# A change to a kernel

A Trainium2 kernel in Tile. Each change is traced through the code before it is run; then its result is given, and at the end why.

## The inputs

From the reference program:

~~~python
D_MODEL = 2048
BATCH = 1
SEQ = 256
DEPTH = 2
HEAD_DIM = 64
MIX_WIDTH = D_MODEL
A_WIDTH = MIX_WIDTH // 2
A_HEADS = A_WIDTH // HEAD_DIM
A_KV_HEADS = A_HEADS // 4
WINDOW = 128
B_WIDTH = MIX_WIDTH - A_WIDTH
POOL_WINDOWS = (2, 4, 8, 16)
POOL_GROUPS = len(POOL_WINDOWS)
POOL_GW = B_WIDTH // POOL_GROUPS
C_WIDTH = MIX_WIDTH // 2
C_HEADS = 4
C_DV = C_WIDTH // C_HEADS
C_DQK = C_DV // 2
C_CONV = 4
C_CHUNK = 64
FORGET_BIAS = 3.0
D_WIDTH = MIX_WIDTH - C_WIDTH
D_HEADS = D_WIDTH // HEAD_DIM
D_KV_HEADS = D_HEADS // 4
MOBA_BLOCK = 256
MOBA_TOPK = 3
MOBA_QCHUNK = 32
D_FF = 5632
FFN_CONV = 3
NORM_EPS = 1e-6
NEG_INF = -1e30
EVEN_IN = A_WIDTH + 2 * A_KV_HEADS * HEAD_DIM + B_WIDTH
ODD_IN = 2 * C_HEADS * C_DQK + 2 * C_WIDTH + 2 * C_HEADS + D_WIDTH + 2 * D_KV_HEADS * HEAD_DIM
N_EVEN = (DEPTH + 1) // 2
N_ODD = DEPTH // 2
kernel_name = 'hybrid_swa_pool_mlstm_moba_block'
_drawn_inputs = setup_inputs
def setup_inputs(seed: int = 0) -> dict:
    key = jax.random.key(seed)
    ks = jax.random.split(key, 25)
    D = D_MODEL
    def nrm(k, shape, s):
        return s * jax.random.normal(k, shape, jnp.float32)
    def gain(k, shape):
        return 1.0 + nrm(k, shape, 0.05)
    return {
        'x': nrm(ks[0], (BATCH, SEQ, D), 1.0),
        'c': nrm(ks[1], (BATCH, D), 1.0),
        'ada_w': nrm(ks[2], (DEPTH, D, 6 * D), D ** -0.5),
        'ada_b': nrm(ks[3], (DEPTH, 6 * D), 0.02),
        'norm_mix_pre': gain(ks[4], (DEPTH, D)),
        'norm_mix_post': gain(ks[5], (DEPTH, D)),
        'norm_ffn_pre': gain(ks[6], (DEPTH, D)),
        'norm_ffn_post': gain(ks[7], (DEPTH, D)),
        'ffn_w_up': nrm(ks[8], (DEPTH, D, 2 * D_FF), D ** -0.5),
        'ffn_conv_w': nrm(ks[9], (DEPTH, FFN_CONV, D_FF), FFN_CONV ** -0.5),
        'ffn_conv_b': nrm(ks[10], (DEPTH, D_FF), 0.02),
        'ffn_w_down': nrm(ks[11], (DEPTH, D_FF, D), D_FF ** -0.5),
        'ev_w_in': nrm(ks[12], (N_EVEN, D, EVEN_IN), D ** -0.5),
        'ev_w_out': nrm(ks[13], (N_EVEN, MIX_WIDTH, D), MIX_WIDTH ** -0.5),
        'ev_sinks': nrm(ks[14], (N_EVEN, A_HEADS), 1.0),
        'ev_pool_w': nrm(ks[15], (N_EVEN, POOL_GROUPS, POOL_GW, POOL_GW), POOL_GW ** -0.5),
        'ev_pool_b': nrm(ks[16], (N_EVEN, POOL_GROUPS, POOL_GW), 0.02),
        'ev_pool_scale': gain(ks[17], (N_EVEN, B_WIDTH)),
        'od_w_in': nrm(ks[18], (N_ODD, D, ODD_IN), D ** -0.5),
        'od_w_out': nrm(ks[19], (N_ODD, MIX_WIDTH, D), MIX_WIDTH ** -0.5),
        'od_conv_w': nrm(ks[20], (N_ODD, C_CONV, 2 * C_HEADS * C_DQK), C_CONV ** -0.5),
        'od_conv_b': nrm(ks[21], (N_ODD, 2 * C_HEADS * C_DQK), 0.02),
        'od_gate_b': jnp.concatenate([nrm(ks[22], (N_ODD, C_HEADS), 0.1),
                                      FORGET_BIAS + nrm(ks[23], (N_ODD, C_HEADS), 0.1)], axis=-1),
        'od_mh_norm': gain(ks[24], (N_ODD, C_WIDTH)),
    }
def setup_inputs(seed=0):
    import zlib
    import numpy as np
    out = dict(_drawn_inputs(seed))
    spreads = {}
    factors = {'ffn_conv_b': 6.084, 'ev_pool_b': 5.836, 'od_conv_b': 8.0, 'od_mh_norm': 13.896}
    for name, (base, spread) in spreads.items():
        noise = np.random.default_rng([zlib.crc32(name.encode()), seed]).standard_normal(out[name].shape)
        drawn = base * np.exp(spread * noise) if base else spread * noise
        out[name] = __import__('jax').numpy.asarray(drawn.astype(out[name].dtype))
    for name, factor in factors.items():
        out[name] = (out[name] * factor).astype(out[name].dtype)
    return out
~~~

## The kernel

This version passes the check below.

~~~python
from contextlib import ExitStack
import numpy as np
import concourse.bass as bass
import concourse.tile as tile
from concourse import mybir
from concourse._compat import with_exitstack
F32 = mybir.dt.float32
F32R = mybir.dt.float32r
AF = mybir.ActivationFunctionType
OP = mybir.AluOpType
AX = mybir.AxisListType
PSUM = bass.MemoryType.PSUM
D = 2048
T = 256
NK = D // 128
FF = 5632
NF = FF // 128
EPS = 1e-6
FAR = -2.6e32
FF_CHUNKS = ((0, 12), (12, 12), (24, 12), (36, 8))
SLOTS = (3, 2)
EARLY = (3, 5, 7, 9, 10)
ATAG = "aw"
GR = 37
N0 = 12
N1 = 24
ADA_0 = 48
ADA_FIRST = 1.0
PACE_0 = (2.7, 2.7, 1, 1, 0.5)
ADA_PACE = (0.8, 0.5, 0.3)
SH_M, SC_M, GT_M, SH_F, SC_F, GT_F = range(6)
PE_Q = 0
DVE_ADA = ([(0, s, b) for b in range(4 * PE_Q, NK) for s in (SC_F, SH_F)] + [(0, GT_F, b) for b in range(NK)]
           + [(1, s, b) for s in (SC_M, SH_M, GT_M, SC_F, SH_F, GT_F) for b in range(NK)])
PAIRS = [(8 * t + j, 8 * t + 4 + j) for t in range(2) for j in range(4)]
HEADS = np.array([64 * h + e for pr in PAIRS for h in pr for e in range(64)])
def cols(v):
    return v.reshape(-1, 128).T
def w_tiles(w):
    k, m = w.shape
    return w.reshape(k // 128, 128, m // 128, 128).transpose(2, 1, 0, 3)
def w_halves(w):
    k, m = w.shape
    return w.reshape(2, 8, 128, m // 256, 256).transpose(3, 0, 2, 1, 4).reshape(-1, 128, 8, 256)
def w_quarters(w):
    k, m = w.shape
    w = w.reshape(4, 4, 128, m // 512, 4, 128).transpose(0, 3, 2, 4, 1, 5)
    return w.reshape(4, m // 512, 128, 16, 128)
def w_moving(w):
    k, m = w.shape
    return w.reshape(k // 512, 4, 128, m // 512, 512).transpose(3, 0, 2, 1, 4)
def ada_quarters(sc, sh):
    w = np.stack([sc.reshape(D, 4, 4, 4, 32), sh.reshape(D, 4, 4, 4, 32)], axis=4)
    w = w.transpose(1, 0, 3, 4, 2, 5).reshape(4, 8, 2, 128, 1024)
    return w.transpose(0, 1, 3, 2, 4)
class Smalls:
    def __init__(self):
        self.at, self.n = {}, 0
    def add(self, name, n):
        self.at[name] = (self.n, n)
        self.n += n
SM = Smalls()
for l in range(2):
    SM.add(f"ada_b{l}", 96)
    for nm in ("norm_mix_pre", "norm_mix_post", "norm_ffn_pre", "norm_ffn_post"):
        SM.add(f"{nm}{l}", NK)
    SM.add(f"ffn_w{l}", 3 * NF)
    SM.add(f"ffn_b{l}", NF)
SM.add("pool_b", 8)
SM.add("pool_scale", 8)
SM.add("sinks", 16)
SM.add("od_w", 32)
SM.add("od_b", 8)
SM.add("mh", 8)
SM.add("gate_b", 2)
def lay_out(i):
    f = lambda n: np.asarray(i[n])
    a = {}
    a["x"] = f("x")[0]
    c = f("c")[0]
    a["c_col"] = cols(c)
    a["c_row"] = c[None]
    aw = f("ada_w")
    sec = lambda l, s: aw[l][:, s * D:(s + 1) * D]
    a["ada_m"] = ada_quarters(sec(0, SC_M), sec(0, SH_M))
    a["ada_f"] = ada_quarters(sec(0, SC_F), sec(0, SH_F))
    a["ada_g"] = sec(0, GT_M).reshape(D, NK, 4, 32).transpose(0, 2, 1, 3).reshape(NK, 128, D)
    a["ada_dve"] = np.stack([sec(l, s)[:, 128 * b:128 * b + 128].T for l, s, b in DVE_ADA])
    ev = f("ev_w_in")[0]
    a["ev_first"] = w_quarters(np.concatenate([ev[:, 1024:1280], ev[:, :1024][:, HEADS], ev[:, 1536:1792]], axis=1))
    a["ev_v"] = w_halves(ev[:, 1280:1536])
    a["ev_p"] = w_tiles(ev[:, 1792:])
    wo = f("ev_w_out")[0]
    a["ev_out"] = w_moving(np.concatenate([wo[:1024][HEADS], wo[1024:]]))
    a["pool_w"] = f("ev_pool_w")[0].reshape(4, 2, 128, 256).transpose(2, 0, 1, 3)
    od = f("od_w_in")[0]
    a["od_qk"] = w_tiles(od[:, :1024])
    a["od_v"] = w_halves(od[:, 1024:2048])
    a["od_o"] = w_tiles(od[:, 2048:3072])
    g = od[:, 3072:3080]
    z = np.zeros((D, 28), g.dtype)
    a["od_g"] = np.concatenate([g[:, :4], z, g[:, 4:]], axis=1).reshape(NK, 128, 36).transpose(1, 0, 2)
    q = od[:, 3080:4104][:, HEADS]
    a["od_first"] = w_quarters(np.concatenate([od[:, 4104:4360], q[:, :256]], axis=1))
    a["od_q"] = w_tiles(q[:, 256:])
    a["od_vd"] = w_halves(od[:, 4360:4616])
    wo = f("od_w_out")[0]
    a["od_out"] = w_moving(np.concatenate([wo[1024:][HEADS], wo[:1024]]))
    up, dn = f("ffn_w_up"), f("ffn_w_down")
    for l, n in ((0, N1), (1, 4)):
        pairs = up[l].reshape(D, 2, NF, 128)[:, ::-1, :n // 2].transpose(0, 2, 1, 3).reshape(D, 128 * n)
        a[f"up_first{l}"] = w_quarters(pairs)
    a["up"] = np.stack([w_tiles(up[l]) for l in range(2)])
    a["down"] = np.stack([w_moving(dn[l]) for l in range(2)])
    sm = np.zeros((128, SM.n), np.float32)
    def put(name, v):
        o, n = SM.at[name]
        sm[:, o:o + n] = v
    for l in range(2):
        put(f"ada_b{l}", cols(f("ada_b")[l]))
        for nm in ("norm_mix_pre", "norm_mix_post", "norm_ffn_pre", "norm_ffn_post"):
            put(f"{nm}{l}", cols(f(nm)[l]))
        put(f"ffn_w{l}", np.concatenate([cols(f("ffn_conv_w")[l][j]) for j in range(3)], axis=1))
        put(f"ffn_b{l}", cols(f("ffn_conv_b")[l]))
    put("pool_b", cols(f("ev_pool_b")[0].reshape(-1)))
    put("pool_scale", cols(f("ev_pool_scale")[0]))
    put("sinks", np.broadcast_to(f("ev_sinks")[0], (128, 16)))
    put("od_w", np.concatenate([cols(f("od_conv_w")[0][j]) for j in range(4)], axis=1))
    put("od_b", cols(f("od_conv_b")[0]))
    put("mh", cols(f("od_mh_norm")[0]))
    gb = np.zeros((128, 2), np.float32)
    gb[0:4, 0] = f("od_gate_b")[0][:4]
    gb[0:4, 1] = f("od_gate_b")[0][4:]
    put("gate_b", gb)
    a["smalls"] = sm
    return {k: np.ascontiguousarray(v) for k, v in a.items()}
@with_exitstack
def trunk(ctx: ExitStack, tc: tile.TileContext, A, out):
    nc = tc.nc
    const = ctx.enter_context(tc.tile_pool(name="const", bufs=1))
    wst = ctx.enter_context(tc.tile_pool(name="wst", bufs=4))
    whp = ctx.enter_context(tc.tile_pool(name="whp", bufs=6))
    wlp = ctx.enter_context(tc.tile_pool(name="wlp", bufs=5))
    gr = ctx.enter_context(tc.tile_pool(name="gr", bufs=GR))
    sml = ctx.enter_context(tc.tile_pool(name="sml", bufs=4))
    pp = ctx.enter_context(tc.tile_pool(name="pp", bufs=8, space=PSUM))
    ALL = slice(None)
    def granule(dt=F32, shape=(128, 2, T)):
        return gr.tile(list(shape), dt, name="g", tag="g")
    def half(name, dt=F32):
        return sml.tile([128, T], dt, name=name, tag="t", bufs=4)
    def bank(shape):
        return pp.tile(list(shape), F32, name="ps", tag="ps")
    smalls = const.tile([128, SM.n], F32, name="smalls")
    c_col = const.tile([128, NK], F32, name="c_col")
    c_rep = const.tile([128, NK, 32], F32, name="c_rep")
    c_row = const.tile([128, D], F32, name="c_row")
    X = [const.tile([128, D], F32, name=f"x{t}") for t in range(2)]
    nc.sync.dma_start(c_col, A["c_col"])
    nc.scalar.activation(c_col, c_col, AF.Silu)
    nc.vector.tensor_copy(c_rep, c_col[:, :, None].to_broadcast([128, NK, 32]))
    def x_part(t, c):
        return X[t][:, 512 * c:512 * c + 512]
    def sm(name, j=None, n=1):
        o, w = SM.at[name]
        return smalls[:, o:o + w] if j is None else smalls[:, o + j:o + j + n]
    ones = const.tile([128, 128], F32, name="ones")
    nc.vector.memset(ones, 1.0)
    ones_r = const.tile([128, 128], F32R, name="ones_r")
    nc.vector.tensor_copy(ones_r, ones)
    ident = const.tile([128, 128], F32, name="ident")
    nc.gpsimd.affine_select(ident, ones, pattern=[[-1, 128]], compare_op=OP.is_equal, fill=0.0,
                            base=0, channel_multiplier=1)
    eps = const.tile([128, 1], F32, name="eps")
    nc.vector.memset(eps, EPS)
    dist = const.tile([128, 384], F32, name="dist")
    def distances(windowed):
        for q0, cs in ((0, slice(0, 128)), (128, slice(128, 384))):
            n = cs.stop - cs.start
            d = dist[:, cs]
            nc.gpsimd.iota(d, pattern=[[1, n]], base=-q0, channel_multiplier=-1, allow_small_or_imprecise_dtypes=True)
            nc.gpsimd.affine_select(d, d, pattern=[[-1, n]], compare_op=OP.is_ge, fill=FAR,
                                    base=q0, channel_multiplier=1)
            if windowed and q0:
                nc.gpsimd.affine_select(d, d, pattern=[[1, n]], compare_op=OP.is_gt, fill=FAR,
                                        base=128 - q0, channel_multiplier=-1)
        return dist
    after = const.tile([128, T], F32, name="after")
    nc.gpsimd.memset(after, 0.0)
    nc.gpsimd.affine_select(after, after, pattern=[[1, T]], compare_op=OP.is_ge, fill=-1e32,
                            base=0, channel_multiplier=-1)
    class Behind:
        gen, pace, due, count, fillers = iter(()), 0.0, 0.0, 0, []
        marks, marked = (), 0
        def push(self):
            with ExitStack() as after_norm:
                if self.marked > 0:
                    self.marked -= 1
                    for ins in self.marks:
                        after_norm.enter_context(tc.issue_after(ins))
                next(self.gen, None)
            self.count += 1
        def step(self):
            self.due += self.pace
            while self.due >= 1:
                self.due -= 1
                self.push()
            for f in list(self.fillers):
                if next(f, 1) == 1:
                    self.fillers.remove(f)
        def fill(self, f):
            self.fillers.append(f)
            return f
        def drain(self, *fs):
            for f in fs:
                for _ in f:
                    pass
                if f in self.fillers:
                    self.fillers.remove(f)
        def finish(self):
            for _ in self.gen:
                pass
    behind = Behind()
    def load(src, shape=(128, NK, 128), tag="w"):
        w = wst.tile(list(shape), F32, name="w", tag=tag, bufs=SLOTS[tag == "a"])
        nc.sync.dma_start(w, src)
        return w
    def split(src, hi, lo):
        nc.scalar.activation(hi, src, AF.Copy)
        nc.vector.tensor_tensor(lo, src, hi.bitcast(F32), op=OP.subtract)
    def load_split(src, shape=(128, NK, 128)):
        w = load(src, shape)
        n = shape[1]
        parts = []
        for i in range(2):
            a, b = (n // 2) * i, n if i else n // 2
            hi = whp.tile([128, b - a, shape[2]], F32R, name="whi", tag="whi")
            lo = wlp.tile([128, b - a, shape[2]], F32R, name="wlo", tag="wlo")
            split(w[:, a:b, :], hi, lo)
            parts.append((hi, lo))
        behind.step()
        def at(i):
            hi, lo = parts[i // (n // 2) if i < n else 1]
            i %= n // 2
            return hi[:, i, :], lo[:, i, :]
        return at
    def mm3(ps, lhs, rhs, first, last, **kw):
        (lh, ll), (rh, rl) = lhs, rhs
        nc.tensor.matmul(ps, lh, rh, start=first, stop=False, **kw)
        nc.tensor.matmul(ps, lh, rl, start=False, stop=False, **kw)
        nc.tensor.matmul(ps, ll, rh, start=False, stop=last, **kw)
    def products(srcs, act, nk=NK):
        W = [load_split(s, (128, nk, 128)) for s in srcs]
        PS = [bank((128, T)) for _ in srcs]
        for k in range(nk):
            for w, ps in zip(W, PS):
                mm3(ps, w(k), act(k), k == 0, k == nk - 1)
        return PS
    def first_products(name, norm, between, pre=()):
        groups = A[name].shape[1]
        acc = [bank((128, 2, T)) for _ in range(2 * groups)]
        PS = [acc[m // 2][:, m % 2, :] for m in range(4 * groups)]
        for q in range(4):
            norm.scale(slice(4 * q, 4 * q + 4))
            for k in range(4 * q, 4 * q + 4):
                norm.tile(k)
            with ExitStack() as behind_norm:
                if q == 0:
                    for ins in norm.marks:
                        behind_norm.enter_context(tc.issue_after(ins))
                W = list(pre) if q == 0 else []
                W += [load_split(A[name][q, g]) for g in range(len(W), groups)]
                for g in range(groups):
                    for k in range(4):
                        for m in range(4):
                            mm3(PS[4 * g + m], W[g](4 * m + k), norm.tile(4 * q + k),
                                q + k == 0 and m % 2 == 0, q == 3 and k == 3, skip_group_check=True)
                        between(q, 4 * g + k)
        return PS
    def first_halves(name, norm, between, pre, done):
        groups = A[name].shape[1] // 2
        n = 4 * groups
        def banks():
            acc = [bank((128, 2, T)) for _ in range(n // 2)]
            return acc, [acc[m // 2][:, m % 2, :] for m in range(n)]
        def part(PS, g, q, last, W=None):
            W = W or load_split(A[name][q, g])
            for k in range(4):
                for m in range(4):
                    mm3(PS[4 * (g % groups) + m], W(4 * m + k), norm.tile(4 * q + k),
                        q + k == 0 and m % 2 == 0, k == 3 and q == last, skip_group_check=True)
        def quarter(q):
            norm.scale(slice(4 * q, 4 * q + 4))
            for k in range(4 * q, 4 * q + 4):
                norm.tile(k)
        acc, PS = banks()
        for q in range(2):
            quarter(q)
            with ExitStack() as behind_norm:
                if q == 0:
                    for ins in norm.marks:
                        behind_norm.enter_context(tc.issue_after(ins))
                for g in range(groups):
                    part(PS, g, q, 1, pre[g] if q == 0 and g < len(pre) else None)
                    between()
        held = []
        for a in acc:
            h = granule()
            nc.scalar.activation(h, a, AF.Copy)
            held += [h[:, 0, :], h[:, 1, :]]
        acc, PS = banks()
        for q in range(4):
            if q > 1:
                quarter(q)
            for g in range(groups):
                part(PS, groups + g, q, 3)
                between()
        out = {}
        for m in range(n):
            out[n + m] = PS[m]
        yield out
        for g in range(groups):
            acc = [bank((128, 2, T)) for _ in range(2)]
            PS = {4 * g + m: acc[m // 2][:, m % 2, :] for m in range(4)}
            W = [load_split(A[name][q, g]) for q in (2, 3)]
            for q in (2, 3):
                for k in range(4):
                    for m in range(4):
                        mm3(PS[4 * g + m], W[q - 2](4 * m + k), norm.tile(4 * q + k),
                            q + k == 2 and m % 2 == 0, q == 3 and k == 3, skip_group_check=True)
            for m in PS:
                nc.vector.tensor_tensor(held[m], PS[m], held[m], op=OP.add)
            yield {m: held[m] for m in PS}
    def product(src, act):
        return products([src], act)[0]
    def drain(g):
        for _ in g:
            pass
    def tok(a, t):
        return tuple(p[:, 128 * t:128 * t + 128] for p in a)
    def product_tok(srcs, act, dst):
        ps = [bank((128, 256)) for _ in range(2)]
        for h, src in enumerate(srcs):
            w = load_split(src, (128, 8, 256))
            for k in range(8):
                for t in range(2):
                    mm3(ps[t], tok(act(8 * h + k), t), w(k), h + k == 0, h == 1 and k == 7)
        for t in range(2):
            nc.scalar.activation(dst[:, t, :], ps[t], AF.Copy)
    mod = {(l, s): const.tile([128, NK], F32, name=f"mod{l}{s}") for l in range(2) for s in range(6)}
    ada_b = lambda l, s: sm(f"ada_b{l}", s * NK, NK)
    def ada_pair(name, q, sc, sh):
        ps = bank((128, 8, 32))
        for k2 in range(8):
            w = load(A[name][q, k2], (128, 2, 1024), ATAG[k2 % 2] if sc == SC_M else "a")
            for r in range(2):
                k = 2 * k2 + r
                for j in range(4):
                    nc.tensor.matmul(ps[32 * j:32 * j + 32], c_rep[:, k, :], w[:, r, 256 * j:256 * j + 256],
                                     start=k == 0, stop=k == NK - 1, tile_position=(0, 32 * j))
            if k2 < 7:
                yield
        tr = sml.tile([128, 8, 32], F32, name="tr", tag="t", bufs=4)
        nc.vector.transpose(tr.rearrange("p a b -> p (a b)"), ps.rearrange("p a b -> p (a b)"))
        c = slice(4 * q, 4 * q + 4)
        for s, a in ((sc, 0), (sh, 4)):
            nc.vector.tensor_tensor(mod[0, s][:, c], tr[:, a:a + 4, 0], ada_b(0, s)[:, c], op=OP.add)
        yield
    def ada_gate():
        ps = bank((128, 512))
        for k in range(NK):
            w = load(A["ada_g"][k], (128, 1, D), "a")
            for j in range(4):
                nc.tensor.matmul(ps[32 * j:32 * j + 32, :], c_rep[:, k, :], w[:, 0, 512 * j:512 * j + 512],
                                 start=k == 0, stop=k == NK - 1, tile_position=(0, 32 * j))
            if k < NK - 1:
                yield
        for i in range(2):
            c = slice(8 * i, 8 * i + 8)
            tr = sml.tile([128, 8, 32], F32, name="tr", tag="t", bufs=4)
            nc.vector.transpose(tr.rearrange("p a b -> p (a b)"), ps[:, 256 * i:256 * i + 256])
            nc.vector.tensor_tensor(mod[0, GT_M][:, c], tr[:, :, 0], ada_b(0, GT_M)[:, c], op=OP.add)
        yield
    def ada_rows(n0, n1):
        for n in range(n0, n1):
            l, s, b = DVE_ADA[n]
            m = mod[l, s][:, b:b + 1]
            w = load(A["ada_dve"][n], (128, 1, D), "a")[:, 0, :]
            nc.vector.scalar_tensor_tensor(w, w, 1.0, c_row, op0=OP.mult, op1=OP.mult, accum_out=m)
            nc.vector.tensor_tensor(m, m, ada_b(l, s)[:, b:b + 1], op=OP.add)
            yield
    def rstd2(ss):
        st = sml.tile([128, 2, 2], F32, name="r2", tag="r2", bufs=3)
        m, r = st[:, 0, :], st[:, 1, :]
        nc.vector.tensor_reduce(m, ss, axis=AX.X, op=OP.add)
        root = nc.scalar.activation(m, m, AF.Sqrt, bias=eps, scale=1.0 / D)
        nc.vector.reciprocal(r, m)
        return r, root
    def sums():
        return sml.tile([128, 2, 4], F32, name="ss", tag="ss", bufs=4)
    def square_sum(src, acc):
        nc.scalar.activation(granule(shape=(128, 512)), src, AF.Square, accum_out=acc)
    class Norm:
        def __init__(self, ss, l, sc, sh, gain):
            r, root = rstd2(ss)
            self.diag = []
            for t in range(2):
                d = sml.tile([128, 128], F32, name="diag", tag="diag", bufs=2)
                last = nc.vector.tensor_scalar(d, ident, r[:, t:t + 1], None, op0=OP.mult)
                self.diag.append(d)
            self.marks = [root.ins, last.ins]
            behind.marks, behind.marked = self.marks, 4
            self.s = sml.tile([128, NK], F32, name="s", tag="s", bufs=2)
            self.sc, self.b, self.gain = mod[l, sc], mod[l, sh], sm(gain)
            self.H = {}
        def scale(self, c):
            nc.vector.scalar_tensor_tensor(self.s[:, c], self.sc[:, c], 1.0, self.gain[:, c], op0=OP.add, op1=OP.mult)
        def tile(self, k):
            if k not in self.H:
                ps = bank((128, T))
                for t in range(2):
                    nc.tensor.matmul(ps[:, 128 * t:128 * t + 128], X[t][:, 128 * k:128 * k + 128], self.diag[t],
                                     start=True, stop=True)
                h = half("h")
                nc.scalar.activation(h, ps, AF.Identity, scale=self.s[:, k:k + 1], bias=self.b[:, k:k + 1])
                g = granule(F32R)
                nc.vector.tensor_copy(g[:, 0, :], h)
                nc.vector.tensor_tensor(g[:, 1, :], h, g[:, 0, :].bitcast(F32), op=OP.subtract)
                self.H[k] = g[:, 0, :], g[:, 1, :]
            return self.H[k]
    def preload_sqrt(src):
        d = sml.tile([128, 1], F32, name="d", tag="d", bufs=1)
        nc.scalar.activation(d, src, AF.Sqrt)
    class Post:
        def __init__(self, l, gt, gain, then):
            self.l, self.gt, self.gain, self.then = l, gt, gain, then
            self.Y = {}
            self.ss = sums()
        def gates(self):
            a = sml.tile([128, NK], F32, name="a", tag="a", bufs=1)
            ar = sml.tile([128, 2, NK], F32R, name="ar", tag="ar", bufs=1)
            nc.vector.tensor_tensor(a, mod[self.l, self.gt], sm(self.gain), op=OP.mult)
            nc.vector.tensor_copy(ar[:, 0, :], a)
            nc.vector.tensor_tensor(ar[:, 1, :], a, ar[:, 0, :].bitcast(F32), op=OP.subtract)
            def diagonals(q):
                dg = []
                for e in range(2):
                    dg.append(granule(F32R, (128, 4, 128)))
                    nc.vector.tensor_tensor(dg[e], ident[:, None, :].to_broadcast([128, 4, 128]),
                                            ar[:, e, 4 * q:4 * q + 4].bitcast(F32)[:, :, None].to_broadcast([128, 4, 128]),
                                            op=OP.mult)
                return dg
            dg = diagonals(0)
            yield
            self.row = []
            for q in range(4):
                ps = bank((128, 512))
                for e in range(2):
                    nc.tensor.matmul(ps, ones_r, dg[e].rearrange("p a b -> p (a b)"), start=e == 0, stop=e == 1)
                if q < 3:
                    dg = diagonals(q + 1)
                self.row.append(granule(shape=(128, 512)))
                nc.scalar.activation(self.row[q], ps, AF.Copy)
                yield
        def take(self, c, PS, first, last):
            for t in range(2):
                ps = PS[t]
                if first:
                    self.Y[c, t] = granule(shape=(128, 512))
                y = self.Y[c, t]
                if first and last:
                    square_sum(ps, self.ss[:, t, c:c + 1])
                    nc.vector.tensor_tensor(y, ps, self.row[c], op=OP.mult)
                elif first:
                    nc.scalar.activation(y, ps, AF.Copy)
                else:
                    nc.vector.tensor_tensor(y, ps, y, op=OP.add)
                    if last:
                        square_sum(y, self.ss[:, t, c:c + 1])
                        nc.vector.tensor_tensor(y, y, self.row[c], op=OP.mult)
        def finish(self, each):
            r, _ = rstd2(self.ss)
            for c in range(4):
                for t in range(2):
                    x = x_part(t, c)
                    nc.vector.scalar_tensor_tensor(x, self.Y[c, t], r[:, t:t + 1], x, op0=OP.mult, op1=OP.add)
                    each(t, c, x)
        def finish_norm(self, *norm):
            ss = sums()
            self.finish(lambda t, c, x: square_sum(x, ss[:, t, c:c + 1]))
            return Norm(ss, *norm)
    def product_rows(srcs, acts, post, c, first, last):
        if last and post.l == 0 and post.gt == GT_M:
            behind.pace = PACE_0[1 + c]
        elif last and c == 3:
            behind.pace = 0
        if last and c == 1:
            post.filler = behind.fill(post.gates())
        ps = [bank((128, 512)) for _ in range(2)]
        n = len(acts)
        for q, src in enumerate(srcs):
            w = load_split(src, (128, 4, 512))
            if last and post.then and c == 3 and 4 * q + 4 == n:
                post.pre = [load_split(A[post.then][0, 0])]
            for k in range(4):
                a = acts[4 * q + k]
                for t in range(2):
                    mm3(ps[t], tok(a, t), w(k), q + k == 0, 4 * q + k == n - 1)
        if not last:
            post.take(c, ps, first, last)
        elif c == 0:
            post.held = ps
        else:
            if c == 1:
                behind.drain(post.filler)
                post.take(0, post.held, first, last)
            post.take(c, ps, first, last)
            if c == 2:
                preload_sqrt(post.ss[:, 0, 0:1])
    def key_halves(PS):
        kz = []
        for ps in PS:
            g = granule()
            nc.gpsimd.memset(g, 0.0)
            for e in range(2):
                nc.scalar.activation(g[64 * e:64 * e + 64, e, :], ps[64 * e:64 * e + 64, :], AF.Copy)
                kz.append(g[:, e, :])
        return kz
    def scores(q, kz, mask, h, sink):
        ps = bank((128, 384))
        nc.tensor.matmul(ps[:, 0:128], q[:, 0:128], kz[:, 0:128], start=True, stop=True)
        nc.tensor.matmul(ps[:, 128:384], q[:, 128:256], kz, start=True, stop=True)
        p = sml.tile([128, 384], F32, name="p", tag="p", bufs=6)
        nc.vector.scalar_tensor_tensor(p, mask, 2.0 ** (-(h + 1) / 2), ps, op0=OP.mult, op1=OP.add)
        st = sml.tile([128, 8], F32, name="st", tag="st", bufs=4)
        nm, den, es, rc = (st[:, 2 * i:2 * i + 2] for i in range(4))
        seg = (slice(0, 128), slice(128, 384))
        for i in range(2):
            nc.vector.reduce_max(nm[:, i:i + 1], p[:, seg[i]], axis=AX.X)
        if sink is None:
            nc.vector.tensor_scalar(nm, nm, -1.0, None, op0=OP.mult)
        else:
            nc.vector.tensor_scalar(nm, nm, sink, -1.0, op0=OP.max, op1=OP.mult)
            nc.scalar.activation(es, nm, AF.Exp, bias=sink)
        for i in range(2):
            nc.scalar.activation(p[:, seg[i]], p[:, seg[i]], AF.Exp, bias=nm[:, i:i + 1],
                                 accum_out=den[:, i:i + 1])
        if sink is not None:
            nc.vector.tensor_tensor(den, den, es, op=OP.add)
        nc.vector.reciprocal(rc, den)
        for i in range(2):
            nc.vector.tensor_scalar(p[:, seg[i]], p[:, seg[i]], rc[:, i:i + 1], None, op0=OP.mult)
        return p
    def attention(Q, kz, v, mask, sinks, mix):
        P = None
        for t in range(len(PAIRS) + 1):
            while len(Q) <= min(t, len(PAIRS) - 1):
                yield
            PT = []
            if t:
                for p in P:
                    ps = bank((128, 384))
                    for i in range(3):
                        nc.tensor.transpose(ps[:, 128 * i:128 * i + 128], p[:, 128 * i:128 * i + 128], ident)
                    PT.append(sml.tile([128, 384], F32, name="pt", tag="p", bufs=6))
                    nc.scalar.activation(PT[-1], ps, AF.Copy)
            if t < len(PAIRS):
                P = [scores(Q[t], kz[h // 4], mask, h, None if sinks is None else sinks(h)) for h in PAIRS[t]]
            if t:
                po = bank((128, T))
                for e, h in enumerate(PAIRS[t - 1]):
                    o = po[64 * e:64 * e + 64]
                    vs = lambda i: v[:, i, 64 * (h // 4):64 * (h // 4) + 64]
                    nc.tensor.matmul(o, vs(0), PT[e][:, 0:256], start=True, stop=False, tile_position=(0, 64 * e))
                    nc.tensor.matmul(o[:, 128:256], vs(1), PT[e][:, 256:384], start=False, stop=True,
                                     tile_position=(0, 64 * e))
                split(po, *mix(t - 1))
            yield
    class Copies:
        def __init__(self):
            self.g, self.e = None, 1
        def new(self):
            self.e ^= 1
            if self.e == 0:
                self.g = granule()
            return self.g[:, self.e, :]
        def copy(self, ps, **kw):
            d = self.new()
            nc.scalar.activation(d, ps, AF.Copy, **kw)
            return d
    def new_mix():
        M = {}
        def mix(k):
            if k not in M:
                g = granule(F32R)
                M[k] = g[:, 0, :], g[:, 1, :]
            return M[k]
        return mix
    def tiles(name):
        a = A[name]
        return [a[i] for i in range(a.shape[0])]
    def project_out(name, mix, post):
        for c in range(4):
            product_rows([A[name][c, q] for q in range(4)], [mix(k) for k in range(NK)], post, c, True, True)
        return post
    def pool_consts():
        t = const.tile([128, 16], F32, name="pos")
        nc.gpsimd.iota(t, pattern=[[1, 16]], base=1, channel_multiplier=0, allow_small_or_imprecise_dtypes=True)
        r = const.tile([128, 4, 16], F32, name="rec")
        for g in range(4):
            nc.vector.tensor_scalar(r[:, g, :], t, float(2 << g), None, op0=OP.min)
        nc.vector.reciprocal(r, r)
        return r
    def pool_tile(g, ps, rec):
        pd = sml.tile([128, 16 + T], F32, name="pd", tag="p", bufs=6)
        nc.gpsimd.memset(pd[:, 0:16], 0.0)
        nc.scalar.activation(pd[:, 16:], ps, AF.Copy)
        s = pd
        for i in range(g + 1):
            n, lag = (2 << i) - 1, 1 << i
            z = sml.tile([128, 16 + T], F32, name="pz", tag="p", bufs=6)
            nc.gpsimd.tensor_tensor(z[:, n:], s[:, n:], s[:, n - lag:16 + T - lag], op=OP.add)
            s = z
        d = half("pdiff")
        nc.vector.scalar_tensor_tensor(d, s[:, 16:], 1.0 / (2 << g), pd[:, 16:], op0=OP.mult, op1=OP.subtract)
        nc.vector.tensor_tensor(d[:, 0:16], s[:, 16:32], rec[:, g, :], op=OP.mult)
        nc.vector.tensor_tensor(d[:, 0:16], d[:, 0:16], pd[:, 16:32], op=OP.subtract)
        return d
    def pool_group(g, ds, pw, mix):
        for m in range(2):
            ps = bank((128, T))
            for k in range(2):
                nc.tensor.matmul(ps, pw[:, g, k, 128 * m:128 * m + 128], ds[k], start=k == 0, stop=k == 1)
            j = 2 * g + m
            y = half("py")
            nc.vector.tensor_scalar(y, ps, sm("pool_b", j), sm("pool_scale", j), op0=OP.add, op1=OP.mult)
            split(y, *mix(8 + j))
    def even_layer():
        quarters = [ada_pair("ada_m", q, SC_M, SH_M) for q in range(4)]
        for _ in range(4):
            next(quarters[0])
        for t in range(2):
            for c in range(4):
                nc.sync.dma_start(x_part(t, c), A["x"][128 * t:128 * t + 128, 512 * c:512 * c + 512])
        nc.sync.dma_start(smalls, A["smalls"])
        ss = sums()
        for t in range(2):
            for c in range(4):
                square_sum(x_part(t, c), ss[:, t, c:c + 1])
        norm = Norm(ss, 0, SC_M, SH_M, "norm_mix_pre0")
        drain(quarters[0])
        def between(q, g):
            if q == 0 and g == 4:
                nc.sync.dma_start(c_row, A["c_row"].to_broadcast([128, D]))
                nc.scalar.activation(c_row, c_row, AF.Silu)
            if q < 3 and g in EARLY:
                next(quarters[q + 1])
            if q < 3 and g == N0 - 1:
                drain(quarters[q + 1])
        PS = first_products("ev_first", norm, between)
        act = norm.tile
        kz = key_halves(PS[0:2])
        Q = Copies()
        Q = [Q.copy(ps, scale=0.125) for ps in PS[2:10]]
        behind.pace = PACE_0[0]
        v = granule()
        product_tok(tiles("ev_v"), act, v)
        rec = pool_consts()
        pw = load(A["pool_w"], (128, 4, 2, 256))
        mix = new_mix()
        att = behind.fill(attention(Q, kz, v, distances(True), lambda h: sm("sinks", h), mix))
        ds = [pool_tile(0, PS[10], rec), pool_tile(0, PS[11], rec)]
        next(att)
        pool_group(0, ds, pw, mix)
        src = tiles("ev_p")
        for g in range(1, 4):
            ds = []
            for e in range(2):
                ps = product(src[2 * g - 2 + e], act)
                ds.append(pool_tile(g, ps, rec))
            pool_group(g, ds, pw, mix)
        post = Post(0, GT_M, "norm_mix_post0", "up_first0")
        behind.drain(att)
        return project_out("ev_out", mix, post)
    def gate_rows(act):
        w = load_split(A["od_g"], (128, NK, 36))
        ps = bank((128, T))
        for k in range(NK):
            mm3(ps[0:36, :], w(k), act(k), k == 0, k == NK - 1)
        raw = granule(shape=(128, T))
        nc.gpsimd.memset(raw, 0.0)
        nc.scalar.activation(raw[0:36, :], ps[0:36, :], AF.Copy)
        return raw
    def gates(raw, res):
        pf = bank((128, T))
        nc.tensor.matmul(pf[0:4, :], ident[:, 32:36], raw, start=True, stop=True)
        fi = granule()
        f, i = fi[0:4, 0, :], fi[0:4, 1, :]
        gb = sm("gate_b")
        nc.vector.tensor_scalar(f, pf[0:4, :], gb[0:4, 1:2], None, op0=OP.add)
        nc.vector.tensor_scalar(i, raw[0:4, :], gb[0:4, 0:1], None, op0=OP.add)
        ea = granule()
        e, lf = ea[0:4, 0, :], ea[0:4, 1, :]
        nc.scalar.activation(e, f, AF.Abs)
        nc.scalar.activation(e, e, AF.Exp, scale=-1.0)
        nc.scalar.activation(e, e, AF.Ln, bias=1.0)
        nc.vector.scalar_tensor_tensor(lf, f, 0.0, e, op0=OP.min, op1=OP.subtract)
        bm = granule()
        zero, b = bm[0:4, 0, :], bm[0:4, 1, :]
        nc.vector.memset(zero, 0.0)
        nc.vector.tensor_tensor_scan(b, lf, zero, 0.0, op0=OP.add, op1=OP.add)
        gm = granule()
        nc.gpsimd.memset(gm, 0.0)
        ib = granule(shape=(128, T))
        nc.gpsimd.memset(ib, 0.0)
        nc.vector.tensor_tensor(ib[0:4, :], i, b, op=OP.subtract)
        nc.vector.tensor_tensor_scan(gm[0:4, 0, :], ib[0:4, :], zero, 0.0, op0=OP.max, op1=OP.max)
        nc.vector.tensor_tensor(gm[0:4, 1, :], b, gm[0:4, 0, :], op=OP.add)
        yield
        yield
        pc = bank((128, 2, 4))
        for t in range(2):
            nc.tensor.matmul(pc[:, t, :], ib[:, 128 * t:128 * t + 128], ident[:, 0:4], start=True, stop=True)
        ibc = sml.tile([128, 2, 4], F32, name="ibc", tag="ibc", bufs=1)
        nc.vector.tensor_copy(ibc, pc)
        res += [gm, ibc]
    def mlstm(QK, V, gates, done):
        W, FL, NUM, SUM = {}, {}, {}, {}
        keep = Copies()
        while len(gates) < 2:
            yield
        gm, ibc = gates
        def weights(h):
            q, k = QK[h], QK[4 + h]
            sel = sml.tile([128, 128], F32, name="sel", tag="t", bufs=4)
            nc.vector.tensor_scalar(sel, ones, ident[:, h:h + 1], None, op0=OP.mult)
            pg = bank((128, 2, T))
            nc.tensor.matmul(pg, sel, gm, start=True, stop=True)
            w = sml.tile([128, 384], F32, name="wd", tag="p", bufs=6)
            nc.vector.scalar_tensor_tensor(w[:, 0:256], pg[:, 0, :], -1.0, after, op0=OP.mult, op1=OP.add)
            nc.vector.scalar_tensor_tensor(w[:, 256:384], pg[:, 0, 128:256], -1.0, after[:, 0:128],
                                           op0=OP.mult, op1=OP.add)
            nc.scalar.activation(w[:, 0:256], w[:, 0:256], AF.Exp, bias=ibc[:, 0, h:h + 1])
            nc.scalar.activation(w[:, 256:384], w[:, 256:384], AF.Exp, bias=ibc[:, 1, h:h + 1])
            FL[h] = half("fl")
            nc.scalar.activation(FL[h], pg[:, 1, :], AF.Exp, scale=-1.0)
            ps = bank((128, 384))
            nc.tensor.matmul(ps[:, 0:256], k[:, 0:128], q, start=True, stop=True)
            nc.tensor.matmul(ps[:, 256:384], k[:, 128:256], q[:, 128:256], start=True, stop=True)
            nc.vector.scalar_tensor_tensor(w, ps, 128.0 ** -0.5, w, op0=OP.mult, op1=OP.mult)
            W[h] = w
        def values(h):
            w, fl = W[h], FL[h]
            pd = bank((128, T))
            nc.tensor.matmul(pd, ones, w[:, 0:256], start=True, stop=False)
            nc.tensor.matmul(pd[:, 128:256], ones, w[:, 256:384], start=False, stop=True)
            den = half("den")
            nc.scalar.activation(den, pd, AF.Abs)
            nc.vector.tensor_tensor(fl, den, fl, op=OP.max)
            nc.vector.reciprocal(fl, fl)
            NUM[h] = granule()
            SUM[h] = granule()
            for m in range(2):
                pn = bank((128, T))
                vs = lambda t: V[h][:, t, 128 * m:128 * m + 128]
                nc.tensor.matmul(pn, vs(0), w[:, 0:256], start=True, stop=False)
                nc.tensor.matmul(pn[:, 128:256], vs(1), w[:, 256:384], start=False, stop=True)
                nc.vector.tensor_tensor(NUM[h][:, m, :], pn, fl, op=OP.mult)
                nc.scalar.activation(SUM[h][:, m, :], NUM[h][:, m, :], AF.Square)
        def squares(h):
            pr = bank((128, T))
            for m in range(2):
                nc.tensor.matmul(pr, ones, SUM[h][:, m, :], start=m == 0, stop=m == 1)
            SUM[h] = keep.copy(pr)
        for i in range(6):
            while len(V) < min(i, 4):
                yield
            if i < 4:
                weights(i)
            if 0 < i < 5:
                values(i - 1)
            if i > 1:
                squares(i - 2)
            yield
        for h in range(4):
            ms = SUM[h]
            nc.scalar.activation(ms, ms, AF.Sqrt, bias=eps, scale=1.0 / 256)
            nc.vector.reciprocal(ms, ms)
            nc.vector.tensor_tensor(NUM[h], NUM[h], ms[:, None, :].to_broadcast([128, 2, T]), op=OP.mult)
            done.append(NUM[h])
            if h % 2:
                yield
    def odd_layer(norm, pre):
        def between(q, g):
            if q == 1:
                behind.pace = ADA_PACE[1]
        PS = first_products("od_first", norm, between, pre)
        act = norm.tile
        kz = key_halves(PS[:2])
        Q = []
        qc = Copies()
        for ps in PS[2:]:
            Q.append(qc.copy(ps, scale=0.125))
        v = granule()
        product_tok(tiles("od_vd"), act, v)
        mix = new_mix()
        att = behind.fill(attention(Q, kz, v, distances(False), None, mix))
        for src in tiles("od_q"):
            Q.append(qc.copy(product(src, act), scale=0.125))
        G = []
        gate = behind.fill(gates(gate_rows(act), G))
        keep = Copies()
        QK = []
        for t, src in enumerate(tiles("od_qk")):
            ps = product(src, act)
            z = keep.new()
            cw = lambda j: sm("od_w", 8 * j + t)
            nc.scalar.activation(z, ps, AF.Identity, scale=cw(3), bias=sm("od_b", t))
            for lag in (1, 2, 3):
                nc.vector.scalar_tensor_tensor(z[:, lag:], ps[:, :T - lag], cw(3 - lag), z[:, lag:],
                                               op0=OP.mult, op1=OP.add)
            QK.append(z)
        behind.drain(gate)
        for z in QK:
            nc.scalar.activation(z, z, AF.Silu)
        src = tiles("od_v")
        C, V = [], []
        mem = behind.fill(mlstm(QK, V, G, C))
        for h in range(4):
            v = granule()
            product_tok(src[2 * h:2 * h + 2], act, v)
            V.append(v)
        behind.drain(att)
        O = Copies()
        os = []
        post = Post(1, GT_M, "norm_mix_post1", "up_first1")
        def finish(t):
            c, o = C[t // 2][:, t % 2, :], os[t]
            nc.vector.scalar_tensor_tensor(c, c, sm("mh", t), o, op0=OP.mult, op1=OP.mult)
            split(c, *mix(8 + t))
        n = 0
        for t, src in enumerate(tiles("od_o")):
            ps = product(src, act)
            os.append(O.new())
            nc.scalar.activation(os[t], ps, AF.Sigmoid)
            while n < t and n // 2 < len(C):
                finish(n)
                n += 1
        behind.drain(mem)
        for t in range(n, 8):
            finish(t)
        return project_out("od_out", mix, post)
    def ffn(l, norm, pre):
        act = norm.tile
        post = Post(l, GT_F, f"norm_ffn_post{l}", None if l else "od_first")
        up = A["up"][l]
        dn = A["down"][l]
        cw = lambda j, t: sm(f"ffn_w{l}", NF * j + t)
        def gated(f, pg, pu):
            z = half("z")
            nc.scalar.activation(z, pg, AF.Identity, scale=cw(2, f), bias=sm(f"ffn_b{l}", f))
            for lag in (1, 2):
                nc.vector.scalar_tensor_tensor(z[:, lag:], pg[:, :T - lag], cw(2 - lag, f), z[:, lag:],
                                               op0=OP.mult, op1=OP.add)
            nc.scalar.activation(z, z, AF.Gelu_apprx_tanh)
            nc.vector.tensor_tensor(z, pu, z, op=OP.mult)
            g = granule(F32R)
            split(z, g[:, 0, :], g[:, 1, :])
            return g[:, 0, :], g[:, 1, :]
        for ci, (f0, n) in enumerate(FF_CHUNKS):
            hid, PS = {}, []
            if ci == 0:
                def between(q, g):
                    if l == 0 and q < 2 and behind.count < ADA_0 and (g % 2 or (q, g) > (1, 8)):
                        behind.push()
                    while (l, q, g) == (0, 1, N0 - 1) and behind.count < ADA_0:
                        behind.push()
                    if q == 2:
                        behind.pace = ADA_PACE[2 * l]
                def behind_half():
                    if behind.count < ADA_0:
                        behind.due += ADA_FIRST
                        while behind.due >= 1:
                            behind.due -= 1
                            behind.push()
                    else:
                        behind.pace = ADA_PACE[0]
                if l == 0:
                    ready = first_halves("up_first0", norm, behind_half, pre, None)
                    for some in ready:
                        for m in sorted(some)[::2]:
                            hid[m // 2] = gated(m // 2, some[m], some[m + 1])
                    behind.pace = ADA_PACE[0]
                else:
                    PS = first_products(f"up_first{l}", norm, between, pre)
            for f in range(f0, f0 + n):
                if f in hid:
                    continue
                if 2 * f < len(PS):
                    pg, pu = PS[2 * f:2 * f + 2]
                else:
                    pg = product(up[NF + f], act)
                    pu = product(up[f], act)
                hid[f] = gated(f, pg, pu)
            hid = [hid[f] for f in range(f0, f0 + n)]
            last = ci == len(FF_CHUNKS) - 1
            for c in range(4):
                product_rows([dn[c, f0 // 4 + q] for q in range(n // 4)], hid, post, c, ci == 0, last)
        return post
    def turns(*gens):
        gens = list(gens)
        while gens:
            for g in list(gens):
                if next(g, 1) == 1:
                    gens.remove(g)
                else:
                    yield
    def chain(*gens):
        for g in gens:
            yield from g
    behind.gen = chain(turns(ada_gate(), chain(*(ada_pair("ada_f", q, SC_F, SH_F) for q in range(PE_Q)), ada_rows(0, NK))),
                       ada_rows(NK, len(DVE_ADA)))
    post = even_layer()
    for l in range(2):
        if l:
            norm = post.finish_norm(1, SC_M, SH_M, "norm_mix_pre1")
            post = odd_layer(norm, post.pre)
        norm = post.finish_norm(l, SC_F, SH_F, f"norm_ffn_pre{l}")
        post = ffn(l, norm, post.pre)
    post.finish(lambda t, c, x: nc.sync.dma_start(out[128 * t:128 * t + 128, 512 * c:512 * c + 512], x))
def kernel(**inputs):
    import concourse.bacc as _bacc
    from concourse.bass_utils import run_bass_kernel_spmd as _run
    nc = _bacc.Bacc("TRN2", target_bir_lowering=False, num_devices=1)
    arrays, aps = {}, {}
    for name, a in lay_out(inputs).items():
        arrays[f"in_{name}_dram"] = a
        aps[name] = nc.dram_tensor(f"in_{name}_dram", a.shape, mybir.dt.from_np(a.dtype), kind="ExternalInput").ap()
    out = nc.dram_tensor("out_0_dram", (T, D), F32, kind="ExternalOutput").ap()
    with tile.TileContext(nc) as tc:
        trunk(tc, aps, out)
    r = _run(nc, [arrays], core_ids=[0])
    return np.asarray(r.results[0]["out_0_dram"])[None]
~~~

## The check

Each version is built for the chip and then run in the instruction-level simulator with its race detector on. The run must end, and the outputs must be finite and agree with the reference within bounds. A version can fail by a data race, a semaphore race, a deadlock, NaN or inf, wrong values, a read of memory that it has not written, or a refusal by the build. The simulator fills memory that was never written with NaN and refuses most reads of bytes that still belong to an earlier tile. Tile gives a tile its slot at its first write; tiles of one tag take their slots in the order in which the code first writes them, while other ready work may be reordered; a deadlock over slots is found when the kernel is built.

## Change 1, to the kernel above

~~~diff
--- before.py
+++ after.py
@@ -26,7 +26,7 @@
 N1 = 24
 ADA_0 = 48
 ADA_FIRST = 1.0
-PACE_0 = (2.7, 2.7, 1, 1, 0.5)
+PACE_0 = (1.5,1.5,1,1,0.5)
 ADA_PACE = (0.8, 0.5, 0.3)
 SH_M, SC_M, GT_M, SH_F, SC_F, GT_F = range(6)
 PE_Q = 0
@@ -918,7 +918,7 @@
     def chain(*gens):
         for g in gens:
             yield from g
-    behind.gen = chain(turns(ada_gate(), chain(*(ada_pair("ada_f", q, SC_F, SH_F) for q in range(PE_Q)), ada_rows(0, NK))),
+    behind.gen = chain(chain(ada_gate(), chain(*(ada_pair("ada_f", q, SC_F, SH_F) for q in range(PE_Q)), ada_rows(0, NK))),
                        ada_rows(NK, len(DVE_ADA)))
     post = even_layer()
     for l in range(2):
~~~

### Trace

1. Hunk 1 lowers `PACE_0` entries 0 and 1 from 2.7 to 1.5. They set how many `behind.push()` calls each `load_split` makes in the first layer's mixer. Hunk 2 replaces `turns` by `chain`: `ada_gate` now runs whole before `ada_rows(0, NK)`. Touched: order of first writes in tag "a" (2 slots), one "ps" bank, two "tr" tiles of tag "t", and the times at which `mod[0, GT_M]`, `mod[0, SC_F]`, `mod[0, SH_F]` and later columns are written.

2. Push numbering. `ada_gate` yields 15 times under `if k < NK - 1` and once at its end: 16 pushes, the last doing the transposes and `mod[0, GT_M]`. With `PE_Q = 0` the inner chain is empty, so push 17 is row 0 and push 17+n is row n. `DVE_ADA` begins SC_F, SH_F per block: block b is rows 2b and 2b+1, so blocks 0..7 end at push 32 and block 15 at push 48. Rows 32..47 are GT_F (push 64).

3. Does the gate finish before `post.gates()` reads it? Pace is 0 through `first_products`. At 1.5: `ev_v` has 2 tiles, `ev_p` has 768/128 = 6, so 8 steps give 12 pushes. `project_out` c=0 has 4 steps, 6 pushes: 18. Push 16 falls in the third step of c=0. The filler is registered at c=1 and first advanced in `step` after that step's push 19. All 16 columns of `mod[0, GT_M]` are written by then; `behind.step` ordering closes this with three pushes in hand.

4. Start of the first FFN. c=1 and c=2 at pace 1 add 8: 26. c=3 at 0.5 has 4 loads plus the `post.pre` load: 2.5. Total 28 pushes, `due` 0.5, so rows 0..11 and blocks 0..5 are written. The old pace gave 42 here, so the margin shrank. `quarter(0)` reads blocks 0..3: covered.

5. Does `quarter(1)` read blocks 6 and 7 before their writers? `up_first0` has 3072/512 = 6 groups, so `groups` is 3, and the pace is still 0.5.
   - g=0 uses `pre[0]`, no step; `behind_half` makes due 1.5: push 29, due 0.5.
   - g=1: step makes 1.0: push 30, due 0; `behind_half`: push 31.
   - g=2: step 0.5; `behind_half` 1.5: push 32, due 0.5.
   Then `quarter(1)` runs, needing rows 8..15, pushes 25..32. Row 15 is push 32. There is no slack at all, yet every value is a binary fraction, so the count is exact.

6. Later quarters. Nine further parts at 1.5 (q=1, then second pass q=0 and 1) add 13.5 + 0.5 = 14: push 46, due 0. `quarter(2)` needs push 40. In q=2: g=0 reaches 47 with due 0.5, g=1's step reaches 48. `quarter(3)` needs 48, so it is met; afterwards `behind_half` sets pace 0.8.

7. Later readers. Ten steps follow in `first_halves`: about 56. Then 100 loads precede the last chunk's down product and 6 more precede pace 0: about 140. GT_F needs 64, before c=1 of the last chunk: met. Layer 1's SC_M and SH_M end at push 96, its GT_M at 112: met. Its SC_F and SH_F end at 144; the odd layer adds about 23 at 0.5 (loads of the last two quarters of `od_first`, `od_vd`, `od_q`, gates, `od_qk`, `od_v`, `od_o`, three output columns), reaching the full 160. Its GT_F thus also precedes its read.

8. Slots and banks. Can the gate's long-lived bank exhaust eight? It opens in `ev_v`, beside one bank of `PS[10:12]`, two of `product_tok` and attention banks that are evacuated in the same step; it closes in c=0, before `post.held` is joined by c=1's pair. The old version closed it at push 31, also in c=0. Tag "a" tiles are consumed by PE or DVE in the push that loads them, so two slots recycle in code order. The "tr" tiles are read in that same push.

9. `marks`: pushes 1..4 now carry only DMA and PE work, so the edges on ACT and DVE add nothing there. Pushes 29..32 carry rows queued behind the diagonals on DVE; those diagonals need only earlier work, so no cycle forms. The PSUM bank's PE-to-DVE handover and every moved row are still tracked by Tile.

10. Weighing: no reader overtakes its writer. The riskiest read is `self.sc[:, c]` and the bias for blocks 4..7 in `quarter(1)`, closed exactly by push 32 from g=2's `between()`. The forecast is that the version passes.

Verdict before the run: it passes the check (chance of passing: 93 in 100).

### Result

The version passed the check.

## Why change 1 passed

A near version read memory that it had not written, or went out of bounds:

~~~text
RuntimeError: Attempt to read data for sbuf tensor mod02_101 (id: 20) accessed memory that's uninitialized
~~~

From that version to this one:

~~~diff
--- before.py
+++ after.py
@@ -27,5 +27,5 @@
 ADA_0 = 48
 ADA_FIRST = 1.0
-PACE_0 = (1.0,1,1,1,0)
+PACE_0 = (1.5,1.5,1,1,0.5)
 ADA_PACE = (0.8, 0.5, 0.3)
 SH_M, SC_M, GT_M, SH_F, SC_F, GT_F = range(6)
@@ -919,5 +919,5 @@
         for g in gens:
             yield from g
-    behind.gen = chain(turns(ada_gate(), chain(*(ada_pair("ada_f", q, SC_F, SH_F) for q in range(PE_Q)), ada_rows(0, NK))),
+    behind.gen = chain(chain(ada_gate(), chain(*(ada_pair("ada_f", q, SC_F, SH_F) for q in range(PE_Q)), ada_rows(0, NK))),
                        ada_rows(NK, len(DVE_ADA)))
     post = even_layer()
~~~

The near version stops on `mod02_101`, named by `mod{l}{s}`: layer 0, `GT_M`. With `turns`, `ada_gate` gets odd pushes only, so its 16th, the one that writes `mod[0, GT_M]`, is push 31. With `PACE_0 = (1.0,1,1,1,0)` the 8 loads of `ev_v` and `ev_p` and the 4 of c=0 give 12 pushes. At c=1 the filler `post.gates()` first advances after push 13 and reads that tile; no other code reads `mod[0, GT_M]`, so this is the failing read.

Here `chain(ada_gate(), ...)` makes the gate's last push number 16, and pace 1.5 gives 18 pushes before c=1 and 19 before the filler. Both edits count: by the code, 1.5 with `turns` would still need push 31, and pace 1.0 with `chain` would reach 13 of 16 (not run).

The tightest later place is `quarter(1)` of `first_halves`. It needs row 15, push 32, and `between()` after g=2 makes exactly push 32: 28 from the mixer, then 29, 30, 31, 32.

The deciding rule comes from the code and the message: a generator's write must be emitted before the code emits its reader.

On a chip. No chip run of this version is shown, and a pass in the simulator leaves that open.

The trace in hindsight. The forecast was right. Step 3 decided it: push 16 against a first read after push 19, which is the tile in the near version's message. Step 5 closed the tightest count, push 32 for `quarter(1)`. Recounting gives 28, 32, 46, 48, 56 and 140 pushes as in steps 4 to 7. The result settles, for the build and simulator, the doubts on slots and PSUM banks in step 8 and on `marks` in step 9. No step rested on left-out lines.

To carry over. When a change alters the pace or the interleaving of a background generator, count its pushes up to each first read of what it writes, carrying the fractional remainder, and compare with the push that holds the write.
